# A change to a kernel

A Trainium2 kernel in raw Bass. Each change is traced through the code before it is run; then its result is given, and at the end why.

## The inputs

From the reference program:

~~~python
D_MODEL = 1024
BATCH = 1
SEQ = 512
DEPTH = 2
MEM_TOKENS = 256
HEAD_DIM = 64
ROPE_THETA = 500000.0
PARTIAL_ROT = HEAD_DIM // 4
Q_BLOCK = 128
RMS_EPS = 1e-6
LN_EPS = 1e-5
DSA_HEADS = 8
DSA_TOPK = 256
IDX_HEADS = 4
IDX_DIM = 64
MLA_HEADS = 8
MLA_Q_RANK = 384
MLA_KV_RANK = 256
MLA_NOPE = 64
MLA_ROPE = 32
MLA_V = 64
DIFF_HEADS = 4
DIFF_DIM = 64
SGU_CHUNK = 128
SGU_GROUPS = 8
SGU_WIDTH = 512
MEM_HEADS = 4
MEM_DIM = 128
N_BRANCH = 5
BRANCH_WIDTH = 512
SPLIT_SIZES = (
    DSA_HEADS * HEAD_DIM, HEAD_DIM, HEAD_DIM,
    IDX_HEADS * IDX_DIM, IDX_DIM, IDX_HEADS,
    MLA_Q_RANK, MLA_KV_RANK, MLA_ROPE,
    2 * DIFF_HEADS * DIFF_DIM, 2 * DIFF_HEADS * DIFF_DIM, DIFF_HEADS * 2 * DIFF_DIM,
    SGU_WIDTH, SGU_WIDTH,
    MEM_HEADS * MEM_DIM,
    N_BRANCH * BRANCH_WIDTH,
    N_BRANCH * D_MODEL,
)
IN_WIDTH = sum(SPLIT_SIZES)
GRID_W = 64
CTX_LEN = 256
N_MIXERS = 2
EPS = 1e-6
NA_HEADS = 16
NA_HEAD_DIM = D_MODEL // NA_HEADS
WIN_H = 8
WIN_W = 16
def setup_inputs(seed=0):
    out = dict(first_inputs(seed))
    for name, value in second_inputs(seed + 1).items():
        if name != "x":
            out[name + "_2"] = value
    return out
def setup_inputs(seed=0):
    import zlib
    import numpy as np
    out = dict(_drawn_inputs(seed))
    spreads = {}
    factors = {'mla_q_norm_g': 8.0,
     'mla_kv_norm_g': 8.0,
     'diff_norm_g': 7.207,
     'sgu_ln_g': 7.553,
     'sgu_ln_b': 8.0,
     'sgu_b': 5.641,
     'mem_norm_g': 8.0,
     'norm1_g_2': 6.371,
     'norm2_g_2': 3.035,
     'na_q_gain_2': 8.0,
     'na_k_gain_2': 8.0,
     'na_rpb_2': 6.578,
     'hg_lower_2': 5.584,
     'hg_norm_g_2': 8.0}
    for name, (base, spread) in spreads.items():
        noise = np.random.default_rng([zlib.crc32(name.encode()), seed]).standard_normal(out[name].shape)
        drawn = base * np.exp(spread * noise) if base else spread * noise
        out[name] = jnp.asarray(drawn.astype(out[name].dtype))
    for name, factor in factors.items():
        out[name] = (out[name] * factor).astype(out[name].dtype)
    return out
~~~

## The kernel

This version passes the check below. Parts that the changes do not touch are left out, as marked.

~~~python
import math
from contextlib import ExitStack, contextmanager
import numpy as np
import concourse.bass as bass
from concourse import mybir
F32 = mybir.dt.float32
F32R = mybir.dt.float32r
I32 = mybir.dt.int32
ALU = mybir.AluOpType
ACT = mybir.ActivationFunctionType
AX = mybir.AxisListType
P = 128
# ... lines 13 to 26 left out
HGH = 8
# ... lines 28 to 45 left out
class Core:
    RAW = 2
    SPLIT = 2
    ROOM = 2048
    def __init__(self, nc, ctx):
# ... lines 51 to 53 left out
        self.ring = pair_of(nc, ctx, "w", [P, self.SPLIT, self.ROOM])
# ... lines 55 to 60 left out
    def sem(self, name):
        self.serial += 1
        s = self.nc.alloc_semaphore(f"{name}_{self.serial}")
        self.spent.append(s)
        return s
    @contextmanager
    def stage(self, *names):
        if len(self.spent) > 110:
            self.flush(keep=(self.mm, self.high_done, self.low_done, *self.landed))
        sems = [self.sem(n) for n in names]
        with self.nc.Block() as block:
            yield (block, *sems)
    def flush(self, keep=()):
        kept = [s for s in self.spent if any(s is k for k in keep)]
        self.nc.clear_and_free_semaphores([s for s in self.spent if not any(s is k for k in keep)])
        self.nc.all_engine_barrier()
        self.spent = kept
    def begin(self, jobs):
        self.jobs, self.issued, self.taken, self.split_n = jobs, 0, 0, 0
        self.landed = [self.sem(f"landed{i}") for i in range(self.RAW)]
        self.mm = self.sem("products_done")
        self.high_done, self.low_done = self.sem("high_parts"), self.sem("low_parts")
        self.high_n = self.low_n = 0
        self.plan = []
        self.mm_n = 0
        self.release = {}
        whole = [j for j in range(len(jobs)) if not jobs[j][3]]
        self.turn = {j: n for n, j in enumerate(whole)}
        self.whole = whole
    def take(self, n=1):
        js = list(range(self.taken, self.taken + n))
        self.taken += n
        return js if n > 1 else js[0]
    def raw_w(self, j):
        nk, n = self.jobs[j][:2]
        return self.raw[:, j % self.RAW, 0:nk * n].rearrange("p (k n) -> p k n", k=nk)
    def w(self, j):
        nk, n = self.jobs[j][:2]
        s = self.turn[j] % self.SPLIT
        return Pair(*(x[:, s, 0:nk * n].rearrange("p (k n) -> p k n", k=nk) for x in (self.ring.hi, self.ring.lo)))
    def load(self, sp):
        while self.issued < min(self.taken + self.RAW + self.SPLIT, len(self.jobs)):
            j = self.issued
            if self.jobs[j][3] and j >= self.taken + self.RAW:
                break
            if j >= self.RAW:
                if self.jobs[j - self.RAW][3]:
                    if j - self.RAW not in self.release:
                        break
                    sp.wait_ge(self.mm, self.release[j - self.RAW])
                else:
                    sp.wait_ge(self.low_done, self.turn[j - self.RAW] + 1)
            for ap, k0, c0 in self.jobs[j][2]:
                nk, n = ap.shape[1], ap.shape[2]
                sp.dma_start(self.raw_w(j)[:, k0:k0 + nk, c0:c0 + n], ap).then_inc(self.landed[j % self.RAW], 16)
            self.issued += 1
    def low_parts(self, pool, n=None):
        js = self.plan[self.low_n:] if n is None else self.plan[self.low_n:self.low_n + n]
        self.low_n += len(js)
        for j in js:
            pool.wait_ge(self.high_done, self.turn[j] + 1)
            low_part(pool, self.w(j), self.raw_w(j)).then_inc(self.low_done, 1)
    def high_parts(self, act, upto=None):
        while self.high_n < len(self.plan):
            j = self.plan[self.high_n]
            n = self.turn[j]
            if n >= self.SPLIT:
                needed = self.release[self.whole[n - self.SPLIT]]
                if upto is not None and needed > upto:
                    return
                act.wait_ge(self.mm, needed)
            if upto is not None and j >= self.RAW and self.jobs[j - self.RAW][3] and self.release[j - self.RAW] > upto:
                return
            act.wait_ge(self.landed[j % self.RAW], self.landed_value(j))
            act.activation(self.w(j).hi, self.raw_w(j), ACT.Copy).then_inc(self.high_done, 1)
            self.high_n += 1
    def landed_value(self, j):
        return sum(16 * len(self.jobs[i][2]) for i in range(j % self.RAW, j + 1, self.RAW))
    def await_w(self, pe, j):
        if self.jobs[j][3]:
# ... lines 141 to 149 stand in the diff
    def weights(self, block):
        @block.sync
        def _(sp):
            self.start_weights(sp)
        @block.gpsimd
        def _(pool):
            self.low_parts(pool)
def cols(w, l, c0, n):
    return w[bass.ds(l, 1), :, c0:c0 + n].rearrange("a (k p) n -> p (a k) n", p=P)
def passes(pe, out, left, right, first, last):
    pe.matmul(out, left.hi, right.hi, start=first, stop=False)
    pe.matmul(out, left.hi, right.lo, start=False, stop=False)
    return pe.matmul(out, left.lo, right.hi, start=False, stop=last)
def mm_tok(pe, out, x, m, w, c0, n, nk):
    for k in range(nk):
        done = passes(pe, out[:, 0:n], x[:, k, m * P:(m + 1) * P], w[:, k, c0:c0 + n], k == 0, k == nk - 1)
    return done
def mm_feat(pe, out, w, c0, x, tokens, nk, k0=0):
    for t0 in range(0, tokens, 512):
        t1 = min(tokens, t0 + 512)
        for k in range(nk):
            done = passes(pe, out[:, t0:t1], w[:, k0 + k, c0:c0 + P], x[:, k, t0:t1], k == 0, k == nk - 1)
    return done
def products(C, units, dve_also=None, wide=False):
    nb = 4 if wide else 8
    place = C.pair if wide else C.bank
    by_act = [n for n, u in enumerate(units) if u[2]]
    by_dve = [n for n, u in enumerate(units) if u[3]]
    base = C.mm_n
    for n, u in enumerate(units):
        C.release[u[0]] = base + n + 1
    C.mm_n += len(units)
    with C.stage("act_took", "dve_took", "dve_chain") as (block, act_took, dve_took, chain_sem):
        C.weights(block)
        @block.tensor
        def _(pe):
            seen = None
            for n, (j, product, a, v) in enumerate(units):
                if j != seen:
                    C.await_w(pe, j)
                    seen = j
                if n >= nb:
                    if units[n - nb][2]:
                        pe.wait_ge(act_took, by_act.index(n - nb) + 1)
                    if units[n - nb][3]:
                        pe.wait_ge(dve_took, by_dve.index(n - nb) + 1)
                product(pe, place(n % nb)).then_inc(C.mm, 1)
        @block.scalar
        def _(act):
            C.high_parts(act, base)
            for n in by_act:
                act.wait_ge(C.mm, base + n + 1)
                C.high_parts(act, base + n + 1)
                units[n][2](act, place(n % nb)).then_inc(act_took, 1)
            if not by_act:
                for n in range(len(units)):
                    C.high_parts(act, base + n + 1)
            C.high_parts(act)
        @block.vector
        def _(dve):
            if dve_also:
                dve_also(dve, Chain(dve, chain_sem))
            for n in by_dve:
                dve.wait_ge(C.mm, base + n + 1)
                if units[n][2]:
                    dve.wait_ge(act_took, by_act.index(n) + 1)
                units[n][3](dve, place(n % nb)).then_inc(dve_took, 1)
def act_copy(dst, c0=0):
    return lambda act, out: act.activation(dst, out[:, c0:c0 + dst.shape[-1]], ACT.Copy)
def dve_copy(dst, c0=0):
    return lambda dve, out: dve.tensor_copy(dst, out[:, c0:c0 + dst.shape[-1]])
def take_out(n, dst):
    return (act_copy(dst), None) if n % 2 == 0 else (None, dve_copy(dst))
def transposes(C, groups, work_first=None):
    def parts(n):
        if isinstance(groups[n][1], Pair):
            return True, True
        return n % 2 == 0, n % 2 == 1
    acts = [n for n in range(len(groups)) if parts(n)[0]]
    dves = [n for n in range(len(groups)) if parts(n)[1]]
# ... lines 230 to 232 left out
    with C.stage("turned", "act_took", "dve_took", "prepared") as (block, turned, act_took, dve_took, prepared):
# ... lines 234 to 249 left out
        def _(act):
            C.high_parts(act)
# ... lines 252 to 274 left out
def split_tensor(C, src, pair):
    with C.stage("high", "low") as (block, high, low):
        C.weights(block)
        @block.scalar
        def _(act):
            C.high_parts(act)
# ... lines 281 to 299 left out
def norm_feat(C, jobs, scratch=None):
# ... lines 301 to 303 left out
    with ExitStack() as ctx:
# ... lines 305 to 312 left out
        with C.stage("squared", "summed", "rooted", "normed", "chain", "high", "low") as (
# ... lines 314 to 316 left out
            def _(act):
                C.high_parts(act)
# ... lines 319 to 378 left out
def attention(C, name, units, scale, finish, wide=False, biases=None):
    NU = len(units)
    with ExitStack() as ctx:
# ... lines 382 to 400 left out
        with C.stage("scored", "max_found", "exped", "turned", "copied", "summed", "written", "chain", "loaded_even", "loaded_odd", "completed") as (
# ... lines 402 to 413 left out
            def _(pool):
                C.low_parts(pool)
# ... lines 416 to 486 left out
            def _(act):
                C.high_parts(act)
# ... lines 489 to 505 left out
def branch_tail(C, n, o, mixed):
    jobs = C.take(10)
    jg, jm = jobs[:2], jobs[2:]
    base = C.mm_n
    for i, j in enumerate(jg):
        C.release[j] = base + 2 * i + 2
    for fb, j in enumerate(jm):
        C.release[j] = base + 4 + fb + 1
    C.mm_n += 12
    with ExitStack() as ctx:
# ... lines 516 to 519 left out
        with C.stage("turned", "o_ready", "gate_sig", "gated", "high", "low", "merge_sig", "mixed_done", "chain") as (
# ... lines 521 to 545 left out
            def _(act):
                C.high_parts(act, base)
# ... lines 548 to 550 left out
                for fb in range(4):
                    act.wait_ge(C.mm, base + fb + 1)
                    C.high_parts(act, base + fb + 1)
# ... lines 554 to 561 left out
                for fb in range(8):
                    act.wait_ge(C.mm, base + 4 + fb + 1)
                    C.high_parts(act, base + 4 + fb + 1)
# ... lines 565 to 567 left out
                C.high_parts(act)
# ... lines 569 to 602 left out
def rope_tables(C, ctx, positions, consts):
# ... lines 604 to 606 left out
    with ExitStack() as inner:
# ... lines 608 to 612 left out
        with C.stage("positions_in", "angle_steps", "sines") as (block, positions_in, angle_steps, sines):
# ... lines 614 to 638 left out
            def _(act):
                C.high_parts(act)
# ... lines 641 to 670 left out
def tok_units(C, x, nk, dst, width, size=256, tiles=TT):
    units = []
    for c0 in range(0, width, size):
        n = min(size, width - c0)
        j = C.take()
# ... lines 676 to 679 left out
def feat_units(C, x, nk, blocks, T, dst, take=None):
    units = []
    for b in range(blocks):
        if b % 2 == 0:
            j = C.take()
        units.append((j, lambda pe, out, b=b, j=j: mm_feat(pe, out, C.w(j), P * (b % 2), x, T, nk),
                      *(take(b) if take else take_out(b, dst[:, b, 0:T]))))
    return units
def sparse_branch(C, l, w, o):
    nc = C.nc
    with ExitStack() as keep:
# ... lines 691 to 696 left out
        with ExitStack() as tmp:
# ... lines 698 to 726 left out
            with C.stage("dots", "relus", "weighed", "chain") as (block, dots, relus, weighed, chain):
# ... lines 728 to 739 left out
                def _(act):
                    C.high_parts(act)
# ... lines 742 to 780 left out
def mla_down(C, select):
    units = feat_units(C, C.xF, KD, 3, SEQ, None, take=lambda b: (act_copy(C.b_cF[:, b, :]), None))
    units += feat_units(C, C.xF, KD, 2, SEQ, None, take=lambda b: (act_copy(C.b_cF[:, 3 + b, :]), None))
    j = C.take()
# ... lines 785 to 789 left out
    products(C, units, dve_also=also)
def mla_branch(C, l, w, o):
    nc = C.nc
    raw, kr = C.b_cF, C.b_kr
    with ExitStack() as keep:
# ... lines 795 to 813 left out
        with ExitStack() as tmp:
# ... lines 815 to 817 left out
            for c0 in range(2):
                j = C.take()
# ... lines 820 to 844 left out
def diff_branch(C, l, w, o):
    nc = C.nc
    with ExitStack() as keep:
# ... lines 848 to 883 left out
        with ExitStack() as tmp:
            sq = sb("c_sq", [P, TT, 512], tmp)
            ms = sb("c_ms", [P, 16], tmp)
            with C.stage("summed", "rooted", "chain") as (block, summed, rooted, chain):
# ... lines 888 to 902 left out
                def _(act):
                    C.high_parts(act)
                    act.wait_ge(summed, 1)
                    act.activation(ms[:, :], ms[:, :], ACT.Sqrt, bias=C.eps6, scale=1.0 / P).then_inc(rooted, 1)
def sgu_branch(C, l, w, o):
    nc = C.nc
    with ExitStack() as keep:
# ... lines 910 to 921 left out
        products(C, [u for dst in (U, V) for u in tok_units(C, C.xF, KD, dst, 512)])
        with C.stage("params", "turned", "w_ready", "vars", "roots", "normed", "z_done", "chain", "z_used") as (
# ... lines 924 to 932 left out
            def _(pool):
                C.low_parts(pool)
# ... lines 935 to 947 left out
            def _(act):
                C.high_parts(act)
# ... lines 950 to 1001 left out
def layer_params(C, l, w):
    nc = C.nc
    with ExitStack() as ctx:
# ... lines 1005 to 1008 left out
        with C.stage("params", "dotted", "exped", "chain") as (block, params, dotted, exped, chain):
# ... lines 1010 to 1022 left out
            def _(pool):
                C.low_parts(pool)
# ... lines 1025 to 1040 left out
            def _(act):
                C.high_parts(act)
                act.wait_ge(dotted, 1)
                act.activation(sums[:, 2:4], sums[:, 0:2], ACT.Exp).then_inc(exped, 1)
def project_add(C, src, nk, dst, T, gains=None, wide=False, per_job=2):
    units = []
    for f in range(KD):
        if f % per_job == 0:
            j = C.take()
# ... lines 1050 to 1059 left out
    products(C, units, wide=wide)
# ... lines 1061 to 1065 left out
        C.xF = pair_of(nc, ctx, "xF", [P, KD, SEQ])
        C.memF = spare
        C.cos, C.sin = rope_tables(C, ctx, w["positions"], None)
        small = sb("small", [P, 13 + 8 + 1 + P])
        C.par, C.neg_lam, C.sub_gain = small[:, 0:13], small[:, 21:22], small[:, 22:22 + P]
# ... lines 1071 to 1095 left out
    sp.dma_start(dst, row, allow_slow_non_contiguous=True).then_inc(sem, 16)
# ... lines 1097 to 1119 left out
def modulation(C, w, ada, small):
    nc = C.nc
    with ExitStack() as ctx:
# ... lines 1123 to 1131 left out
        with C.stage("columns_in", "sigmoids", "silu_done", "chain", "prepared", "exped") as (
# ... lines 1133 to 1145 left out
            def _(pool):
                C.low_parts(pool)
# ... lines 1148 to 1154 left out
            def _(act):
                C.high_parts(act)
# ... lines 1157 to 1178 left out
        for l in range(2):
            with ExitStack() as inner:
                rows = inner.enter_context(nc.sbuf_tensor(f"ada_rows_{l}", [2, 6 * D], F32))
                units = []
                for i in range(24):
                    j = C.take()
# ... lines 1185 to 1194 left out
                with C.stage("turned", "added") as (block, turned, added):
# ... lines 1196 to 1202 left out
                    def _(act):
                        C.high_parts(act)
# ... lines 1205 to 1220 left out
def neighborhood(C, w, ada, small, hF):
    nc = C.nc
    TA = 6
    with ExitStack() as ctx:
# ... lines 1225 to 1235 left out
        with ExitStack() as tmp:
            sq = sb("na_sq", [P, 2, D], tmp)
            ms = sb("na_ms", [P, 2, TA, NAH], tmp)
            with C.stage("squared", "summed", "rooted", "inverted", "scaled") as (block, squared, summed, rooted, inverted, scaled):
# ... lines 1240 to 1245 left out
                def _(act):
                    C.high_parts(act)
# ... lines 1248 to 1268 left out
                def _(pool):
                    C.low_parts(pool)
# ... lines 1271 to 1286 left out
        padded = nc.dram_tensor("bias_rows", (NAH * 15, W), F32, kind="Internal").ap()
# ... lines 1288 to 1305 left out
        def load(sp, h):
            for a in range(2):
                base = padded[h * 15 + 1 - a:h * 15 + 2 - a, 0:1]
                src = bass.AP(tensor=base.tensor, offset=base.offset, ap=[[1, 64], [W, 14], [1, 64]])
# ... lines 1310 to 1347 left out
def ffn_half(C, name, hN, gF, T):
    NB = FB // 2
    jobs = C.take(NB)
    base = C.mm_n
    for n, j in enumerate(jobs):
        C.release[j] = base + 2 * (n + 1)
    C.mm_n += 2 * NB
    with ExitStack() as ctx:
        sig = ctx.enter_context(C.nc.sbuf_tensor(f"ffn_sig_{name}", [P, 2, T], F32))
        whole = ctx.enter_context(C.nc.sbuf_tensor(f"ffn_whole_{name}", [P, 2, T], F32))
        with C.stage("sigmoids", "gated", "chain", "high", "low") as (block, sigmoids, gated, chain, high, low):
# ... lines 1359 to 1368 left out
            def _(act):
                C.high_parts(act, base)
                for f in range(NB):
                    act.wait_ge(C.mm, base + 2 * f + 1)
                    C.high_parts(act, base + 2 * f + 1)
# ... lines 1374 to 1381 left out
                C.high_parts(act)
            @block.vector
            def _(dve):
                step = Chain(dve, chain)
                for f in range(NB):
# ... lines 1387 to 1390 left out
                    dve.wait_ge(C.mm, base + 2 * f + 2)
# ... lines 1392 to 1399 left out
def hgrn(C, w, ada, small, hF):
    nc = C.nc
    with ExitStack() as ctx:
# ... lines 1403 to 1408 left out
        with ExitStack() as tmp:
            def st(n, shape):
                return tmp.enter_context(nc.sbuf_tensor(f"hg_{n}", shape, F32))
            b = dict(
                q=st("q", [P, 2, SEQ]),
                V=st("v", [P, 2, 6, P]),
                x=st("x", [P, 2, 768]),
                f=st("f", [P, 2, 768]),
                k=st("k", [P, 2, 768]),
                kdT=st("kdT", [P, 5, P]),
                qd=st("qd", [P, 2, SEQ]),
                X=st("factors", [P, 2, 2, SEQ]),
                AT=st("at", [P, 4, P]),
                S=st("states", [P, 2, 4, P]),
                S0=st("s0", [P, P]),
                edge=st("edge", [P, 2, 6]),
                masks=tmp.enter_context(nc.sbuf_tensor("hg_masks", [P, 8 * P], mybir.dt.uint8)),
                oH=oH, gate=gate, hN=hN)
            with C.stage("cleared", "masks_in") as (block, cleared, masks_in):
                wide_masks = b["f"][:, :, :].rearrange("p d t -> p (d t)")[:, 0:8 * P]
                @block.sync
                def _(sp):
                    sp.dma_start(wide_masks, w["scan_pairs"]).then_inc(masks_in, 16)
                    sp.wait_ge(masks_in, 16)
                @block.vector
                def _(dve):
                    dve.memset(b["AT"][:, :, :], 0.0).then_inc(cleared, 1)
                    dve.wait_ge(masks_in, 16)
                    dve.tensor_copy(b["masks"][:, :], wide_masks).then_inc(cleared, 1)
                    dve.wait_ge(cleared, 2)
            for h in range(-1, HGH):
                scan_head(C, small, h, b)
        norm_feat(C, [(oH[:, h:h + 1, :], oH[:, h:h + 1, :], small["hg_norm"], None, C.eps6) for h in range(HGH)])
        with C.stage("gated") as (block, gated):
            C.weights(block)
            @block.scalar
            def _(act):
                C.high_parts(act)
            @block.vector
            def _(dve):
                for h in range(HGH):
                    dve.tensor_tensor(oH[:, h, :], oH[:, h, :], gate[:, h, :], ALU.mult).then_inc(gated, 1)
                dve.wait_ge(gated, HGH)
        with ExitStack() as tmp:
            og = pair_of(nc, tmp, "hg_og", [P, HGH, SEQ])
            split_tensor(C, oH, og)
            project_add(C, og, KD, hF, SEQ, gains=ada_cols(ada, 1, 2))
def sides(x, lev, first):
    h, at = 64 >> lev, x[:, first, 0:1]
    return bass.AP(tensor=at.tensor, offset=at.offset,
                   ap=[at.ap[0], [2 * h, SEQ // (2 * h)], [h + (-768 if first else 768), 2], [1, h]])
def borders(x, lev, first):
    h = 64 >> lev
    at = x[:, 1, h:h + 1] if first else x[:, 0, h - 1:h]
    return bass.AP(tensor=at.tensor, offset=at.offset,
                   ap=[at.ap[0], [2 * h, SEQ // (2 * h)], [-769 if first else 769, 2], [0, h]])
def scan_head(C, small, h, b):
    scan, project = h >= 0, h + 1 < HGH
    x, f, k, kdT, qd, X, AT, S, S0, edge, oH, hN = (
        b[n] for n in ("x", "f", "k", "kdT", "qd", "X", "AT", "S", "S0", "edge", "oH", "hN"))
    q, V = b["q"][:, h % 2, :], b["V"][:, h % 2, :, :]
    next_q, next_V = b["q"][:, (h + 1) % 2, :], b["V"][:, (h + 1) % 2, :, :]
    next_gate = b["gate"][:, min(h + 1, HGH - 1), :]
    kk = oH[:, max(h, 0), :]
    masks = b["masks"]
    ORDER = ((4, 5, 0, 1, 2), (5, 4, 3, 2, 1))
    INTO = ((0, 1, 2, 3), (3, 2, 1, 0))
    base = C.mm_n
    if project:
        jq, jv, jf = C.take(3)
        C.release[jq], C.release[jv], C.release[jf] = base + 2, base + 8, base + 10
        C.mm_n += 10
    with C.stage("sig_done", "f_ready", "logged", "args", "arg_exps", "factors", "level_done", "picked",
                 "summed", "kd_args", "decays", "kd_done", "qd_done", "turned", "copied", "states_in", "state_done", "out_done",
                 "taken", "act_took", "dve_took", "chain", "pool_chain") as (
            block, sig_done, f_ready, logged, args, arg_exps, factors, level_done, picked,
            summed, kd_args, decays, kd_done, qd_done, turned, copied, states_in, state_done, out_done,
            taken, act_took, dve_took, chain, pool_chain):
        by_act, by_dve = [0, 1, 3, 5, 7, 8, 9], [0, 1, 2, 4, 6]
        place = lambda n: C.pair(2 + n % 2)
# ... lines 1489 to 1495 stand in the diff
                if n >= 2 and n - 2 in by_act:
                    pe.wait_ge(act_took, by_act.index(n - 2) + 1)
                if n >= 2 and n - 2 in by_dve:
                    pe.wait_ge(dve_took, by_dve.index(n - 2) + 1)
            def feature(n, j, c0, t0, t1, k0, k1):
                def go():
                    if (t0, k0) == (0, 0):
                        C.await_w(pe, j)
                        left_out(n)
                    for i in range(k0, k1):
                        last = passes(pe, place(n)[:, t0:t1], C.w(j)[:, i, c0:c0 + P], hN[:, i, t0:t1], i == 0, i == KD - 1)
                    if k1 == KD and t1 == (SEQ if n < 2 else 768):
                        last.then_inc(C.mm, 1)
                return go
            def values(n):
                def go():
                    C.await_w(pe, jv)
                    left_out(n)
                    mm_tok(pe, place(n), hN, n - 2, C.w(jv), 0, P, KD).then_inc(C.mm, 1)
                return go
            parts = []
            if project:
                for n in range(2):
                    parts += [feature(n, jq, P * n, 0, SEQ, 0, 4), feature(n, jq, P * n, 0, SEQ, 4, 8)]
                parts += [values(n) for n in range(2, 8)]
                for n in range(8, 10):
                    parts += [feature(n, jf, P * (n - 8), 0, SEQ, 0, 4), feature(n, jf, P * (n - 8), 0, SEQ, 4, 8),
                              feature(n, jf, P * (n - 8), SEQ, 768, 0, 8)]
            def fill(count):
                for go in parts[:count]:
                    go()
                del parts[:count]
            def level(n):
                pe.wait_ge(factors, n + 1) if n < LEVELS else pe.wait_ge(qd_done, 1)
                if n >= 2:
                    pe.wait_ge(picked, n - 1)
                for c in range(4):
                    s = slice(c * P, (c + 1) * P)
                    left, right = (X[:, n % 2, 0, s], X[:, n % 2, 1, s]) if n < LEVELS else (kk[:, s], q[:, s])
                    last = pe.matmul(C.bank(n % 2)[:, s], left, right, start=True, stop=True)
                last.then_inc(level_done, 1)
            def turn(d):
                pe.wait_ge(kd_done, 1)
                if d:
                    pe.wait_ge(state_done, 1)
                for i, c in enumerate(ORDER[d]):
                    last = pe.transpose(room[:, P * i:P * i + P], x[:, d, c * P:(c + 1) * P], C.ident)
                last.then_inc(turned, 1)
            def state(d):
                pe.wait_ge(copied, d + 1)
# ... lines 1546 to 1558 stand in the diff
            if scan:
                pe.wait_ge(picked, LEVELS + 1)
                pe.wait_ge(state_done, 2)
                for c in range(4):
                    s = slice(c * P, (c + 1) * P)
                    pe.matmul(room[:, s], V[:, c, :], AT[:, c, :], start=True, stop=False)
                    pe.matmul(room[:, s], S[:, 0, c, :], qd[:, 0, s], start=False, stop=False)
                    last = pe.matmul(room[:, s], S[:, 1, c, :], qd[:, 1, s], start=False, stop=True)
                last.then_inc(out_done, 1)
        @block.scalar
        def _(act):
            def take(n):
                if project:
                    act.wait_ge(C.mm, base + n + 1)
                    out = place(n)
                    if n < 2:
                        i = act.activation((next_q, next_gate)[n], out[:, 0:SEQ], ACT.Sigmoid)
                    elif n < 8:
                        i = act.activation(next_V[:, n - 2, :], out[:, 0:P], ACT.Copy)
                    else:
                        if scan:
# ... lines 1580 to 1586 stand in the diff
            def copy_turned(d):
                act.wait_ge(turned, d + 1)
                if d:
                    act.wait_ge(states_in, 1)
                act.activation(kdT[:, :, :].rearrange("p c t -> p (c t)"), room, ACT.Copy).then_inc(copied, 1)
            C.high_parts(act, base)
            if scan:
                act.activation(f[:, :, :], x[:, :, :], ACT.Sigmoid).then_inc(sig_done, 1)
                act.activation(k[:, :, :], x[:, :, :], ACT.Sigmoid, scale=-1.0).then_inc(sig_done, 1)
# ... lines 1596 to 1601 stand in the diff
                act.wait_ge(kd_args, 2)
                act.activation(x[:, :, :], x[:, :, :], ACT.Exp).then_inc(decays, 1)
                for d in range(2):
# ... lines 1605 to 1611 stand in the diff
                if n == 2:
                    take(3)
                    if scan:
                        copy_turned(0)
                if n == 3:
                    take(5)
                if n == 4:
                    take(7)
                if n == 6:
                    if scan:
                        copy_turned(1)
                    take(8)
            take(9)
            C.high_parts(act)
            if scan:
                act.wait_ge(out_done, 1)
                act.activation(oH[:, h, :], room[:, 0:SEQ], ACT.Copy).then_inc(taken, 1)
        @block.vector
        def _(dve):
            step = Chain(dve, chain)
            def exponents(n):
                if n >= 2:
                    dve.wait_ge(level_done, n - 1)
                of = lambda a: X[:, n % 2, a, :].rearrange("p (n a t) -> p n a t", a=2, t=64 >> n)
                step(dve.tensor_tensor(of(0), borders(f, n, 0), sides(f, n, 0), ALU.subtract))
                dve.tensor_tensor(of(1), sides(f, n, 1), borders(f, n, 1), ALU.subtract).then_inc(args, 1)
            def pick(n):
                dve.wait_ge(level_done, n + 1)
                if n:
                    dve.wait_ge(picked, n)
                dve.copy_predicated(AT[:, :, :], masks[:, P * n:P * n + P].unsqueeze(1).broadcast_to([P, 4, P]),
                                    C.bank(n % 2).rearrange("p (c t) -> p c t", t=P)).then_inc(picked, 1)
            def take(n):
                if project:
                    dve.wait_ge(C.mm, base + n + 1)
                    out = place(n)
                    if n < 2:
                        dst = (next_q, next_gate)[n]
                        dve.wait_ge(act_took, n + 1)
                        i = dve.tensor_tensor(dst, out[:, 0:SEQ], dst, ALU.mult)
                    else:
                        i = dve.tensor_copy(next_V[:, n - 2, :], out[:, 0:P])
                    i.then_inc(dve_took, 1)
            def states(d):
                dve.wait_ge(states_in, d + 1)
                dve.wait_ge(decays, 3)
                prev = None
                for i, c in enumerate(ORDER[d]):
                    U = room[:, P * i:P * i + P]
                    dst = S0[:, :] if i == 0 else S[:, d, INTO[d][i - 1], :]
                    if i == 0:
                        step(dve.tensor_copy(dst, U))
                    elif i < 4:
                        step(dve.scalar_tensor_tensor(dst, prev, edge[:, d, c:c + 1], U, ALU.mult, ALU.add))
                    else:
                        dve.scalar_tensor_tensor(dst, prev, edge[:, d, c:c + 1], U, ALU.mult, ALU.add).then_inc(state_done, 1)
                    prev = dst
                dve.wait_ge(state_done, d + 1)
            if scan:
                for d in range(2):
                    lb, one_lb = small["lb"][:, d, h:h + 1], small["one_lb"][:, d, h:h + 1]
                    dve.wait_ge(sig_done, 1)
                    dve.tensor_scalar(f[:, d, :], f[:, d, :], one_lb, lb, ALU.mult, ALU.add).then_inc(f_ready, 1)
                for d in range(2):
                    dve.wait_ge(sig_done, 2)
                    one_lb = small["one_lb"][:, d, h:h + 1]
                    step(dve.tensor_scalar(k[:, d, :], k[:, d, :], one_lb, None, ALU.mult))
                dve.wait_ge(logged, 1)
                for d in range(2):
                    for c in range(6):
                        sums = f[:, d, c * P:(c + 1) * P]
# ... lines 1683 to 1700 stand in the diff
                    pick(n)
                    if n + 2 < LEVELS:
                        exponents(n + 2)
                if n == 1:
                    take(4)
                if n == 2:
                    take(6)
                if scan and n in (3, 6):
                    states(n // 6)
        @block.gpsimd
        def _(pool):
            step = Chain(pool, pool_chain)
            def multiply(n):
                pool.wait_ge(arg_exps, n + 1)
                of_k = X[:, n % 2, 0, :].rearrange("p (n a t) -> p n a t", a=2, t=64 >> n)
# ... lines 1716 to 1721 stand in the diff
                        step(pool.tensor_tensor(kk, k[:, 0, 0:SEQ], k[:, 1, 0:SEQ], ALU.add))
                        pool.wait_ge(decays, 4)
                        pool.tensor_tensor(qd[:, :, :], qd[:, :, :], q.unsqueeze(1).broadcast_to([P, 2, SEQ]),
                                           ALU.mult).then_inc(qd_done, 1)
                        C.low_parts(pool, 1)
                    if n == 4:
                        C.low_parts(pool, 1)
            C.low_parts(pool)
def second_block(C, w, hF):
    nc = C.nc
    with ExitStack() as ctx:
        ada = ctx.enter_context(nc.sbuf_tensor("ada", [P, 2, 48, 2], F32))
        cols_ = ctx.enter_context(nc.sbuf_tensor("columns2", [P, 8 + 1 + 16 + 16 + 2 + 32], F32))
        small = {
            "norm_final": cols_[:, 0:8], "hg_norm": cols_[:, 8:9],
            "norm1_g_2": cols_[:, 9:25].rearrange("p (l k) -> p l k", l=2),
            "norm2_g_2": cols_[:, 25:41].rearrange("p (l k) -> p l k", l=2),
            "na_q_gain_2": cols_[:, 41:42], "na_k_gain_2": cols_[:, 42:43],
            "lb": cols_[:, 43:59].rearrange("p (d h) -> p d h", d=2),
            "one_lb": cols_[:, 59:75].rearrange("p (d h) -> p d h", d=2),
        }
        C.flush()
        C.begin(second_jobs(w))
        modulation(C, w, ada, small)
        norm_feat(C, [(hF[:, :, 0:SEQ], hF[:, :, 0:SEQ], small["norm_final"], None, C.eps6)])
        tokens_in(C, w["ctx_2"][0], hF[:, :, SEQ:768], 2, "ctx")
        neighborhood(C, w, ada, small, hF)
        ffn(C, 0, ada, hF, 768)
        hgrn(C, w, ada, small, hF)
        ffn(C, 1, ada, hF, SEQ)
def consts_table():
    p = np.arange(P)
    t = {}
    t["ident"] = np.eye(P)
    diag = np.where(p[None, :] <= p[:, None], 0.0, MASKED)
    t["causal"] = np.concatenate([np.zeros((P, 384)), diag], 1)
    t["tril"] = (p[:, None] <= p[None, :]).astype(np.float64)
    inv = np.concatenate([np.float32(500000.0) ** (-np.arange(0, r, 2, dtype=np.float32) / np.float32(r)) for r in (16, 32)])
    c, kc = p[:, None] % 64, np.arange(64)[None, :]
    start = np.clip(c - 8, 0, 48)
    t["columns"] = np.where((kc >= start) & (kc < start + 16), 0.0, MASKED)
    t["inv_freq"] = np.broadcast_to(inv, (P, 24))
    at, where, out = 0, {}, []
    for k, v in t.items():
        where[k] = (at, v.shape[1])
        at += v.shape[1]
        out.append(v)
    return np.ascontiguousarray(np.concatenate(out, 1).astype(np.float32)), where
def scan_pairs():
    s, t = np.arange(P)[:, None], np.arange(P)[None, :]
    out = []
    for lev in range(7):
        h = 64 >> lev
        out.append((s // (2 * h) == t // (2 * h)) & (s // h != t // h))
    return np.ascontiguousarray(np.concatenate([*out, s == t], 1).astype(np.float32))
def build_program(nc, w, out, stop=None):
    _, where = consts_table()
    NC = sum(n for _, n in where.values())
    with ExitStack() as ctx:
        C = Core(nc, ctx)
        consts = ctx.enter_context(nc.sbuf_tensor("consts", [P, NC + P + 2], F32))
        def const(k):
            a, n = where[k]
            return consts[:, a:a + n]
        C.ident, C.causal, C.tril, C.inv_freq = (const(k) for k in ("ident", "causal", "tril", "inv_freq"))
        C.columns = const("columns")
        C.zeros = C.causal[:, 0:256]
        C.ones = consts[:, NC:NC + P]
        C.eps6, C.eps5 = consts[:, NC + P:NC + P + 1], consts[:, NC + P + 1:NC + P + 2]
        with C.stage("consts_in", "set") as (block, consts_in, done):
            @block.sync
            def _(sp):
                sp.dma_start(consts[:, 0:NC], w["shape_consts"]).then_inc(consts_in, 16)
                sp.wait_ge(consts_in, 16)
            @block.vector
            def _(dve):
                dve.memset(C.ones, 1.0).then_inc(done, 1)
                dve.memset(C.eps6, 1e-6).then_inc(done, 1)
                dve.memset(C.eps5, 1e-5).then_inc(done, 1)
                dve.wait_ge(done, 3)
        C.jobs, C.whole, C.issued, C.taken, C.split_n, C.mm, C.landed, C.high_done, C.low_done = [], [], 0, 0, 0, None, [], None, None
# ... lines 1803 to 1852 left out
~~~

## The check

Each version is built for the chip and then run in the instruction-level simulator with its race detector on. The run must end, and the outputs must be finite and agree with the reference within bounds. A version can fail by a data race, a semaphore race, a deadlock, NaN or inf, wrong values, a read of memory that it has not written, or a refusal by the build. The simulator fills memory that was never written with NaN and refuses most reads of bytes that still belong to an earlier tile.

## Change 1, to the kernel above

~~~diff
--- before.py
+++ after.py
@@ -141,9 +141,9 @@
             pe.wait_ge(self.landed[j % self.RAW], self.landed_value(j))
         else:
             pe.wait_ge(self.low_done, self.turn[j] + 1)
-    def start_weights(self, sp):
+    def start_weights(self, sp, ahead=SPLIT):
         self.load(sp)
-        to = min(self.issued, self.taken + self.SPLIT)
+        to = min(self.issued, self.taken + ahead)
         self.plan = [j for j in self.whole[self.split_n:] if j < to]
         self.split_n += len(self.plan)
         self.high_n = self.low_n = 0
@@ -1489,7 +1489,7 @@
         room = C.pair(1)[:, 0:5 * P]
         @block.sync
         def _(sp):
-            C.start_weights(sp)
+            C.start_weights(sp, 1 if project else C.SPLIT)
         @block.tensor
         def _(pe):
             def left_out(n):
@@ -1546,13 +1546,13 @@
                 for i, c in enumerate(ORDER[d]):
                     last = pe.matmul(room[:, P * i:P * i + P], kdT[:, i, :], V[:, c, :], start=True, stop=True)
                 last.then_inc(states_in, 1)
-            fill(4)
+            fill(6)
             if scan:
                 for n in range(LEVELS + 1):
                     level(n)
-                    fill(2 if n < 3 else 1)
                     if n in (1, 4):
                         turn(n // 4)
+                    fill(2 if n < 2 else 1)
                     if n in (3, 6):
                         state(n // 6)
             fill(len(parts))
@@ -1580,7 +1580,8 @@
                             act.wait_ge(turned, 2)
                         i = act.activation(x[:, n - 8, :], out[:, 0:768], ACT.Copy)
                     i.then_inc(act_took, 1)
-                    C.high_parts(act, base + n + 1)
+                    if n >= 2:
+                        C.high_parts(act, base + n + 1)
             def exps(n):
                 act.wait_ge(args, n + 1)
                 act.activation(X[:, n % 2, :, :], X[:, n % 2, :, :], ACT.Exp).then_inc(arg_exps, 1)
@@ -1596,6 +1597,7 @@
                 act.wait_ge(f_ready, 2)
                 act.activation(f[:, :, :], f[:, :, :], ACT.Ln).then_inc(logged, 1)
             take(0)
+            take(1)
             if scan:
                 exps(0)
                 exps(1)
@@ -1605,7 +1607,7 @@
                     e = 0 if d else P - 1
                     act.activation(edge[:, d, :], f[:, d, e:768:P], ACT.Exp).then_inc(decays, 1)
                 act.activation(qd[:, :, :], f[:, :, 0:SEQ], ACT.Exp).then_inc(decays, 1)
-            take(1)
+            C.high_parts(act, base + 2 if project else base)
             for n in range(2, LEVELS):
                 if scan:
                     exps(n)
@@ -1683,18 +1685,20 @@
                         sums = sums[:, ::-1] if d else sums
                         dve.tensor_tensor_scan(sums, C.ones, sums, 0.0, ALU.mult, ALU.add).then_inc(summed, 1)
                 dve.wait_ge(summed, 12)
+            take(0)
+            if scan:
                 exponents(0)
                 exponents(1)
+            take(1)
+            if scan:
                 for d in range(2):
                     chunks = f[:, d, :].rearrange("p (c t) -> p c t", t=P)
                     e = 0 if d else P - 1
                     dve.tensor_tensor(x[:, d, :].rearrange("p (c t) -> p c t", t=P),
                                       chunks[:, :, e:e + 1].broadcast_to([P, 6, P]), chunks, ALU.subtract).then_inc(kd_args, 1)
-            take(0)
             if scan:
                 dve.wait_ge(decays, 1)
                 dve.tensor_tensor(x[:, :, :], x[:, :, :], k[:, :, :], ALU.mult).then_inc(kd_done, 1)
-            take(1)
             take(2)
             for n in range(LEVELS + 1):
                 if scan:
@@ -1716,6 +1720,7 @@
                 step(pool.tensor_tensor(of_k, of_k, sides(k, n, 0), ALU.mult))
                 pool.tensor_tensor(X[:, n % 2, 1, :], X[:, n % 2, 1, :], q, ALU.mult).then_inc(factors, 1)
             if scan:
+                C.low_parts(pool, 1 if project else None)
                 for n in range(LEVELS):
                     multiply(n)
                     if n == 1:
~~~

### Trace

**Step 1. The hunks, in order.**
- `start_weights(self, sp, ahead=SPLIT)`: `to` becomes `taken + ahead`. It touches `plan`, `split_n`, `high_n` and `low_n`. The call `self.load(sp)` is an unchanged line.
- `scan_head` sync: `C.start_weights(sp, 1 if project else C.SPLIT)`. It affects the split ring, `high_done` and `low_done`.
- PE: `fill(6)` first, `turn` before `fill`, and `fill(2 if n < 2 else 1)`. It touches pairs 2 and 3, `room` (pair 1) and `C.mm`.
- ACT `take`: `high_parts` only for n >= 2.
- ACT: `take(1)` moves up beside `take(0)`.
- ACT: the old `take(1)` place now holds `C.high_parts(act, base + 2 if project else base)`.
- DVE: `take(0)` moves before `exponents(0)`, and `take(1)` before the `kd_args` work.
- Pool: `C.low_parts(pool, 1 if project else None)` is added before the first `multiply`.

**Step 2. Which jobs a stage splits.** Let t be `C.taken` once `jq, jv, jf = C.take(3)` has run, so jq = t-3, jv = t-2, jf = t-1. The next head's jobs are jq' = t, jv' = t+1, jf' = t+2, and the q job after those is t+3. All are used through `C.w(j)`, which reads `self.turn[j]`. That dictionary holds only jobs with a false fourth field, so head jobs are whole jobs.

With ahead = 2, jobs below t+2 were in the plan: jf, jq', jv'. With ahead = 1, jobs below t+1 are. At h = -1, if the stage before used the default, the plan is jf, jq'. At h = 0 it is jv, jf, jq', and so on to h = 6. At h = 7 `project` is false and ahead is 2, so the plan is the one job that follows.

**Step 3. Does the shorter plan still feed this stage's products?** At h = 0, `values(2)` awaits jv through `low_done >= turn[jv] + 1`. ACT runs `C.high_parts(act, base)` first. For jv the needed release is that of `whole[n - 2]`, the previous head's jf, which is that head's last product, so it is at most `base`. Its hi part is made at once. Pool's new `low_parts(pool, 1)` then makes the lo part before `multiply(0)`. So jv arrives.

For jf, `needed` is `release[jq]` = base + 2, met by `high_parts(act, base + 2)` after `take(1)`. For jq' it is `release[jv]` = base + 8, met after `take(7)`. Pool's calls after n = 1 and n = 4 take these two in plan order. The products are fed.

**Step 4. Does the SP queue still get through `load`?** The loop is `while self.issued < min(self.taken + self.RAW + self.SPLIT, len(self.jobs))`, with bound t + 4. It did not change with `ahead`. The previous head's call had bound (t-3) + 4 = t+1, so this call issues j = t+1, t+2 and t+3.

Each has j >= RAW, and for a whole j - RAW the line is `sp.wait_ge(self.low_done, self.turn[j - self.RAW] + 1)`:
- j = t+1 waits on t-1 = jf, which is in this plan.
- j = t+2 waits on t = jq', which is in this plan.
- j = t+3 waits on t+1 = jv', which was in the old plan and is not in the new one.

The `break` lines do not help. The first needs `self.jobs[j][3]` true, and the second stands under the raw branch; jv' is whole.

**Step 5. Can `low_done` reach that value another way?** The only printed increment is `low_part(...).then_inc(self.low_done, 1)`, one per planned job, in plan order. Once this stage's plan is done its value is `turn[jq'] + 1`. SP wants `turn[jv'] + 1`, one more. In h = -1 pool's single call is the final `C.low_parts(pool)`, which walks jf, jq' and ends. In h = 0 the calls 1, 1, 1 and the final one walk jv, jf, jq'. Neither reaches jv'.

**Step 6. Could SP simply hang over into the next stage, where jv' is split?** That needs the other engines to enter the next head while SP is still waiting. The code of `nc.Block` is not printed. The kernel does rely on a join there: `dve.tensor_copy(b["masks"][:, :], wide_masks)` in the "cleared" stage is ordered before ACT overwrites `f`, where `wide_masks` lives, by no shared semaphore but the end of the block.

If the exit did not join, the printed `flush` still would: it calls `self.nc.all_engine_barrier()` whenever `len(self.spent) > 110` on entering a stage. A head stage allocates 23 semaphores, and a flush keeps five. Five heads add 115, so a flush falls between two of the nine heads, after a head with `project` true. Pool would have to pass that barrier before splitting jv', and SP cannot reach it before jv' is split. The circle closes either way.

**Step 7. The first place it bites.** At h = -1, `project` is true and ahead is 1. The stages before are partly left out; under the default bound their issue ends below t+1 in this notation. The SP queue then holds the wait for `turn[t + 1] + 1`. Should the count differ there, h = 0 to h = 5 repeat the pattern exactly as in Step 4.

**Step 8. Remaining reorderings, briefly.** PE's part list has 4 + 6 + 6 = 16 entries: 6 up front, 2 each after n = 0 and n = 1, then 1 for n = 2 to 7, which is 16. `turn(0)` waits `kd_done`, which DVE reaches after `take(1)`; that needs only product 1, in the first fill. `values(2)` waits for `act_took` and `dve_took` of product 0, and DVE's `take(0)` now comes before `exponents(0)`, which needs nothing from PE. ACT's `take(0)` and `take(1)` precede `exps(0)` and need only `fill(6)`. No cycle appears there.

`take(8)` overwrites `x` after `act.wait_ge(turned, 2)`, unchanged. `next_q` uses the other half of `q` from the one pool reads. No new unordered access shows.

**Step 9. Weighing.** The change lowers how far ahead a stage splits weights but leaves how far ahead it loads. The third load of a projecting head must wait for the lo part of jv', work that was pushed into the following stage, behind a barrier that SP must itself reach. This holds on every schedule, at the first projecting heads. The expected failure is a deadlock with SP stuck on `low_done` one short of its target.

Verdict before the run: it deadlocks (chance of passing: 4 in 100).

### Result

The version deadlocked.

~~~text
DeadlockException: Deadlock detected!
simulate(): machine quiescent with 5 timeline(s) still parked — deadlock:
  Core 0: PL waits for SP, SP waits for PL.
  The program has branches, so an instruction said to be still to come may never run.
  Core 0: PL is stuck at I-23966 (EventSemaphore, just before kernel.py:45): barrier_Pool_Activation_PE_DVE_SP_gather (Sem96) is 3 and must be >= 4. SP I-23963 (Drain, just before kernel.py:115) would add 1, but comes 3 instructions after I-23598, where SP is stuck; 84 more instructions would add to it.
  Core 0: SP is stuck at I-23598 (DMACopy, kernel.py:115): low_parts_200 (Sem104) is 58 and must be >= 59. PL I-24549 (TensorTensor, kernel.py:45) would add 1, but comes 3 instructions after I-23966, where PL is stuck; 61 more instructions would add to it.
  Core 0: ACT is stuck at I-23958 (EventSemaphore, just before kernel.py:135): barrier_Pool_Activation_PE_DVE_SP_release (Sem97) is 0 and must be >= 1. PL I-23967 (EventSemaphore, just before kernel.py:45) would add 4, but comes 1 instruction after I-23966, where PL is stuck; 21 more instructions would add to it.
  Core 0: PE is stuck at I-23960 (EventSemaphore, just before kernel.py:160): barrier_Pool_Activation_PE_DVE_SP_release (Sem97) is 0 and must be >= 1. PL I-23967 (EventSemaphore, just before kernel.py:45) would add 4, but comes 1 instruction after I-23966, where PL is stuck; 21 more instructions would add to it.
  ... the rest is left out
~~~

## Trying a fix

Steps 4 to 6 found this fault. SP's line in the message has `low_parts_200` at 58, wanting 59: one short, jv' left unplanned. PL's line has the barrier at 3 of 4, waiting for SP. `load` must take the same `ahead` as the plan.

~~~diff
--- before.py
+++ after.py
@@ -99,6 +99,6 @@
         s = self.turn[j] % self.SPLIT
         return Pair(*(x[:, s, 0:nk * n].rearrange("p (k n) -> p k n", k=nk) for x in (self.ring.hi, self.ring.lo)))
-    def load(self, sp):
-        while self.issued < min(self.taken + self.RAW + self.SPLIT, len(self.jobs)):
+    def load(self, sp, ahead=SPLIT):
+        while self.issued < min(self.taken + self.RAW + ahead, len(self.jobs)):
             j = self.issued
             if self.jobs[j][3] and j >= self.taken + self.RAW:
@@ -143,5 +143,5 @@
             pe.wait_ge(self.low_done, self.turn[j] + 1)
     def start_weights(self, sp, ahead=SPLIT):
-        self.load(sp)
+        self.load(sp, ahead)
         to = min(self.issued, self.taken + ahead)
         self.plan = [j for j in self.whole[self.split_n:] if j < to]
~~~

With `ahead` 1 the last load of a projecting head is t+2, which waits for jq', the last planned job. From h = 0 the loads t, t+1 and t+2 wait for jv, jf and jq', in plan order. The new risk is that jq' now lands within its own head, but only jv's lo part gates it, and pool makes that first. Head 7 returns to the default. A fault in the reordered takes could still show, though the recount finds none. Chance of passing: 88 in 100.

The patched version passed the check.

The run confirms that bounding `load` by the same `ahead` ends the deadlock with every other hunk of the change kept; it was not run on a chip, and no hunk was tested alone. The patch cures the fault and gives up one weight of load-ahead in projecting heads. No other printed place needs mending. The forecast's "lands within its own head" is false: jq' is loaded in the head before its own, which splits it.

## Why change 1 failed

The rule comes from the code: a load may wait only for splits planned no later than its own stage, since a barrier that SP must also reach stands before the next stage's splits. Before the change one number, `SPLIT`, bounded both sides: the last load, `taken + RAW + SPLIT - 1`, waits for job `taken + SPLIT - 1`, the last one planned. The wait circle is made of emitted semaphore waits, so a chip would hang too (not run).

The trace in hindsight. The trace's verdict was right. Step 4 decided it, with the bound that did not change with `ahead`, and Step 5's count held.

Step 6 has one false statement: the masks copy is ordered before ACT overwrites `f` "by no shared semaphore but the end of the block". In the h = -1 head, DVE's `take(0)` follows `dve.wait_ge(cleared, 2)`, PE waits for its `dve_took` before product 2, and ACT's `take(3)` waits for product 3, which PE makes after it. So semaphores also order it.

Step 6's join rested on unprinted `nc.Block` code, with the printed `flush` as fallback; the message settles that a barrier stands there. Step 7's first head rests partly on left-out lines and stays open. Steps 2 and 7 also carry the head names too far: at h = 5 job t+3, and at h = 6 job t, comes after the last head's jobs and is no head's q job. So "exactly as in Step 4" is shown only to h = 4; at h = 5 it needs t+3 to be whole, which no printed line shows. Step 8's finding of no cycle and no new unordered access agrees with the patched version's pass, which keeps those reorderings.

To carry over. When a change shortens how far ahead a stage prepares buffers, recheck the loader's bound beside it: each slot-reuse wait must be met by work planned no later than that stage if a barrier follows.
